# A change to a kernel

A Trainium2 kernel in Tile. Each change is traced through the code before it is run; then its result is given, and at the end why.

## The inputs

From the reference program:

~~~python
D_MODEL = 1024
BATCH = 1
SEQ = 1024
DEPTH = 1
DIFF_HEADS = 4
DIFF_HEAD_DIM = 64
DIFF_V_DIM = 2 * DIFF_HEAD_DIM
DIFF_QK_W = DIFF_HEADS * 2 * DIFF_HEAD_DIM
DIFF_V_W = DIFF_HEADS * DIFF_V_DIM
RET_HEADS = 4
RET_QK_DIM = 128
RET_V_DIM = 128
RET_QK_W = RET_HEADS * RET_QK_DIM
RET_V_W = RET_HEADS * RET_V_DIM
RET_CHUNK = 128
Q_BLOCK = 128
ROPE_THETA = 10000.0
NORM_EPS = 1e-6
D_MIX = DIFF_V_W + RET_V_W
IN_WIDTHS = [DIFF_QK_W, DIFF_QK_W, DIFF_V_W, DIFF_V_W, RET_QK_W, RET_QK_W, RET_V_W, RET_V_W]
D_IN_PROJ = sum(IN_WIDTHS)
IN_SPLITS = [int(v) for v in np.cumsum(IN_WIDTHS)[:-1]]
kernel_name = "hybrid_diffattn_retention_block"
_drawn_inputs = setup_inputs
def setup_inputs(seed: int = 0) -> dict:
    key = jax.random.key(seed)
    ks = jax.random.split(key, 12)
    x = jax.random.normal(ks[0], (BATCH, SEQ, D_MODEL), jnp.float32)
    offsets = jax.random.randint(ks[1], (BATCH, 1), 0, 4096, dtype=jnp.int32)
    positions = (offsets + jnp.arange(SEQ, dtype=jnp.int32)[None, :]).astype(jnp.int32)
    norm_pre_w = 1.0 + 0.01 * jax.random.normal(ks[2], (DEPTH, D_MODEL), jnp.float32)
    w_in = jax.random.normal(ks[3], (DEPTH, D_MODEL, D_IN_PROJ), jnp.float32) * D_MODEL ** -0.5
    lambda_q1 = 0.1 * jax.random.normal(ks[4], (DEPTH, DIFF_HEAD_DIM), jnp.float32)
    lambda_k1 = 0.1 * jax.random.normal(ks[5], (DEPTH, DIFF_HEAD_DIM), jnp.float32)
    lambda_q2 = 0.1 * jax.random.normal(ks[6], (DEPTH, DIFF_HEAD_DIM), jnp.float32)
    lambda_k2 = 0.1 * jax.random.normal(ks[7], (DEPTH, DIFF_HEAD_DIM), jnp.float32)
    diff_subln_w = 1.0 + 0.01 * jax.random.normal(ks[8], (DEPTH, DIFF_V_DIM), jnp.float32)
    w_out = jax.random.normal(ks[9], (DEPTH, D_MIX, D_MODEL), jnp.float32) * D_MIX ** -0.5
    norm_post_w = 1.0 + 0.01 * jax.random.normal(ks[10], (DEPTH, D_MODEL), jnp.float32)
    return {"x": x, "positions": positions, "norm_pre_w": norm_pre_w, "w_in": w_in,
            "lambda_q1": lambda_q1, "lambda_k1": lambda_k1, "lambda_q2": lambda_q2, "lambda_k2": lambda_k2,
            "diff_subln_w": diff_subln_w, "w_out": w_out, "norm_post_w": norm_post_w}
def setup_inputs(seed=0):
    import zlib
    import numpy as np
    out = dict(_drawn_inputs(seed))
    spreads = {}
    factors = {'norm_pre_w': 3.758,
     'lambda_k1': 4.007,
     'lambda_q2': 4.249,
     'diff_subln_w': 8.0,
     'norm_post_w': 8.0}
    for name, (base, spread) in spreads.items():
        noise = np.random.default_rng([zlib.crc32(name.encode()), seed]).standard_normal(out[name].shape)
        drawn = base * np.exp(spread * noise) if base else spread * noise
        out[name] = __import__('jax').numpy.asarray(drawn.astype(out[name].dtype))
    for name, factor in factors.items():
        out[name] = (out[name] * factor).astype(out[name].dtype)
    return out
~~~

## The kernel

This version passes the check below.

~~~python
import math
from contextlib import ExitStack
import numpy as np
import concourse.bass as bass
import concourse.tile as tile
from concourse import mybir
from concourse.masks import make_identity
F32 = mybir.dt.float32
F32R = mybir.dt.float32r
BF16 = mybir.dt.bfloat16
I32 = mybir.dt.int32
AF = mybir.ActivationFunctionType
ALU = mybir.AluOpType
AX = mybir.AxisListType
PSUM = bass.MemoryType.PSUM
DRAM = bass.MemoryType.DRAM
P = 128
S = 1024
D = 1024
NT = S // P
KT = D // P
H = 4
EPS = 1e-6
THETA = 10000.0
LAM_INIT = 0.8 - 0.6 * math.exp(0.0)
NEG = -1e30
C_FREQ = 0
C_QSC = 64
C_VSC = 72
C_OSC = C_VSC + 32
C_RSC = C_OSC + 32
NCST = C_RSC + 32
HEADS = [0, 4, 1, 5, 2, 6, 3, 7]
ORDER = [(0, 0), (1, 0), (0, 1), (1, 1), (2, 0), (2, 1), (3, 0), (3, 1),
         (4, 0), (4, 1), (5, 0), (6, 0), (6, 1), (5, 1), (7, 0), (7, 1)]
def shape_constants():
    c = np.zeros((P, NCST), np.float64)
    c[:, C_FREQ:C_FREQ + 64] = THETA ** (-np.arange(64) / 64.0)
    t = np.arange(S).reshape(NT, P).T
    for h in range(H):
        g = 1.0 - 2.0 ** (-5.0 - h)
        c[:, C_VSC + h * NT:C_VSC + (h + 1) * NT] = g ** (-(t + 1.0)) * 128.0 ** -0.5
        c[:, C_OSC + h * NT:C_OSC + (h + 1) * NT] = g ** (t + 1.0)
        c[:, C_RSC + h * NT:C_RSC + (h + 1) * NT] = g ** (t + 1.0) * 128.0 ** -0.5
    c[:64, C_QSC] = 64.0 ** -0.5
    c[64:, C_QSC] = 1.0
    return c.astype(np.float32)
def two_pi_parts():
    from fractions import Fraction
    inv = Fraction(1) / Fraction(
        "6.28318530717958647692528676655900576839433879875021164194988918461563281257")
    def turn(power):
        t = inv * power
        t -= round(t)
        return t
    def part(t, bits):
        q = Fraction(round(t * 2 ** bits), 2 ** bits)
        return float(q), t - q
    a = turn(2 ** 16)
    a1, r = part(a, 8)
    a2, r = part(r, 16)
    a3 = float(r)
    b = turn(2 ** 4)
    b1, r = part(b, 12)
    b2 = float(r)
    return a1, a2, a3, b1, b2, float(inv)
def body(ctx, tc, x, pos, wpk, wout, vecs, npre, npost, subln, cst, out):
    nc = tc.nc
    def opener(stack):
        return lambda name, bufs, **kw: stack.enter_context(tc.tile_pool(name=name, bufs=bufs, **kw))
    pool = opener(ctx)
    const = pool("const", 1)
    sm_ = pool("sm_", 4)
    sqp = pool("sqp", 2)
    upool = pool("upool", 1)
    whi = pool("whi", 8)
    wlo = pool("wlo", 8)
    wraw = pool("wraw", 4)
    gen = pool("gen", 6)
    rp = pool("rp", 2)
    yp = pool("yp", 2)
    vgp = pool("vgp", 3)
    dram = pool("dram", 1, space=DRAM)
    ps_j = pool("ps_j", 2, space=PSUM)
    ps_s = pool("ps_s", 3, space=PSUM)
    ps_m = pool("ps_m", 3, space=PSUM)
    def pj():
        return ps_j.tile([P, 512], F32, tag="pj", name="pj")
    def pm():
        return ps_m.tile([P, 512], F32, tag="pm", name="pm")
    def g2k(name):
        return gen.tile([P, 512], F32, tag="g", name=name)
    cs = const.tile([P, NCST], F32, name="cs")
    ident = const.tile([P, P], F32, name="ident")
    make_identity(nc, ident)
    mask = const.tile([P, 512], F32, name="mask")
    tri = const.tile([P, P], F32, name="tri")
    sub = const.tile([P, 1], F32, name="sub")
    halves = const.tile([P, 2], F32, name="halves")
    nc.gpsimd.memset(halves, -0.5)
    def rsqrt(dst, src, more):
        nc.vector.tensor_scalar(dst, src, more, None, op0=ALU.add)
        nc.gpsimd.tensor_tensor(dst, dst, halves[:, 0:dst.shape[-1]], op=ALU.pow)
    NB = 16
    lo_turn = [0]
    def split_lo(dst, full, hi):
        lo_turn[0] += 1
        eng = nc.vector if lo_turn[0] % 4 in (2, 3) else nc.gpsimd
        eng.tensor_tensor(dst, full, hi.bitcast(F32), op=ALU.subtract)
    def load_chunk(b, c, staging=None):
        raw = (staging or wraw).tile([P, 2, 256], F32, tag="raw", name="raw")
        nc.sync.dma_start(raw, wpk[b, :, 2 * c:2 * c + 2, :])
        hi = whi.tile([P, 2, 256], F32R, tag="whi", name="whi")
        nc.scalar.copy(hi, raw)
        lo = wlo.tile([P, 2, 256], F32R, tag="wlo", name="wlo")
        split_lo(lo, raw, hi)
        return hi, lo
    def load_block(b):
        return [load_chunk(b, c) for c in range(4)]
    def weight(parts, kt):
        return tuple(part[:, kt % 2, :] for part in parts[kt // 2])
    HT = S // 2
    uh = [upool.tile([P, KT, HT], F32R, tag=f"uh{i}", name=f"uh{i}") for i in range(2)]
    ul = [upool.tile([P, KT, HT], F32R, tag=f"ul{i}", name=f"ul{i}") for i in range(2)]
    cosE = const.tile([P, NT, 64], F32, name="cosE")
    sinE = const.tile([P, NT, 64], F32, name="sinE")
    cosD = const.tile([P, S], F32, name="cosD")
    sinD = const.tile([P, S], F32, name="sinD")
    nlam = const.tile([P, 1], F32, name="nlam")
    def angles(tp, posi):
        a1, a2, a3, b1, b2, inv = two_pi_parts()
        n = NT * 64
        posf = tp.tile([P, NT], F32, name="posf")
        nc.vector.tensor_copy(posf, posi)
        ang = tp.tile([P, n], F32, name="ang")
        for t in range(NT):
            nc.vector.tensor_scalar(ang[:, t * 64:(t + 1) * 64], cs[:, C_FREQ:C_FREQ + 64],
                                    posf[:, t:t + 1], None, op0=ALU.mult)
        M16 = 1.5 * 2.0 ** 39
        M4 = 1.5 * 2.0 ** 27
        M0 = 1.5 * 2.0 ** 23
        def rnd(dst, src, m):
            nc.vector.tensor_scalar(dst, src, m, m, op0=ALU.add, op1=ALU.subtract)
        def frac(dst, src, tmp):
            rnd(tmp, src, M0)
            nc.vector.tensor_tensor(dst, src, tmp, op=ALU.subtract)
        A = tp.tile([P, n], F32, name="A")
        B = tp.tile([P, n], F32, name="B")
        C = tp.tile([P, n], F32, name="C")
        acc = tp.tile([P, n], F32, name="acc")
        t1 = tp.tile([P, n], F32, name="t1")
        t2 = tp.tile([P, n], F32, name="t2")
        rnd(A, ang, M16)
        nc.vector.tensor_tensor(C, ang, A, op=ALU.subtract)
        rnd(B, C, M4)
        nc.vector.tensor_tensor(C, C, B, op=ALU.subtract)
        nc.vector.tensor_scalar(acc, A, a3 * 2.0 ** -16, None, op0=ALU.mult)
        nc.vector.scalar_tensor_tensor(acc, B, b2 * 2.0 ** -4, acc, op0=ALU.mult, op1=ALU.add)
        for src, k in ((A, a1 * 2.0 ** -16), (A, a2 * 2.0 ** -16), (B, b1 * 2.0 ** -4)):
            nc.vector.tensor_scalar(t1, src, k, None, op0=ALU.mult)
            frac(t1, t1, t2)
            nc.vector.tensor_tensor(acc, acc, t1, op=ALU.add)
        nc.vector.scalar_tensor_tensor(acc, C, inv, acc, op0=ALU.mult, op1=ALU.add)
        frac(acc, acc, t2)
        nc.vector.tensor_scalar(t1, acc, 0.25, None, op0=ALU.add)
        frac(t1, t1, t2)
        scale = 6.2831845
        for src, eo, dd in ((t1, cosE, cosD), (acc, sinE, sinD)):
            v = src.rearrange("p (t f) -> p t f", f=64)
            nc.scalar.activation(eo, v, AF.Sin, scale=scale)
        for eo, dd, bufs in ((cosE, cosD, (A, B)), (sinE, sinD, (C, t2))):
            for half in range(2):
                sD = bufs[half].rearrange("p (t g f) -> p t g f", t=4, g=4)
                ev = eo[:, half * 4:(half + 1) * 4, :].rearrange("p t (f two) -> p t f two", two=2)[:, :, :, 0]
                for g in range(4):
                    nc.vector.tensor_copy(sD[:, :, g, :], ev)
                ps = pm()
                for q in range(4):
                    nc.tensor.transpose(ps[:, q * P:(q + 1) * P],
                                        sD[:, q, :, :].rearrange("p g f -> p (g f)"), ident)
                nc.scalar.activation(dd[:, half * 512:(half + 1) * 512], ps, AF.Copy,
                                     scale=cs[:, C_QSC:C_QSC + 1])
    def lambdas(tp):
        lv = tp.tile([P, 256], F32, name="lv")
        nc.sync.dma_start(lv, vecs)
        pr = tp.tile([P, 2, 64], F32, name="pr")
        l4 = lv.rearrange("p (a b f) -> p a b f", a=2, b=2)
        nc.vector.tensor_tensor(pr, l4[:, :, 0, :], l4[:, :, 1, :], op=ALU.mult)
        sm = tp.tile([P, 2], F32, name="sm")
        nc.vector.tensor_reduce(sm, pr, axis=AX.X, op=ALU.add)
        ex = tp.tile([P, 2], F32, name="ex")
        nc.scalar.activation(ex, sm, AF.Exp)
        nc.vector.tensor_tensor(nlam, ex[:, 1:2], ex[:, 0:1], op=ALU.subtract)
        nc.vector.tensor_scalar(nlam, nlam, -LAM_INIT, None, op0=ALU.add)
    def load_x(xin, t):
        xt = xin.tile([P, D], F32, tag="xt", name="xt")
        rows = slice(t * P, (t + 1) * P)
        if t == 0:
            nc.sync.dma_start(xt[:, 0:512], x[rows, 0:512])
            nc.scalar.dma_start(xt[:, 512:], x[rows, 512:])
        else:
            nc.sync.dma_start(xt, x[rows, :])
        return xt
    def norm_tile(xp, t, xt, npw):
        xu = xp.tile([P, D], F32, tag="xu", name="xu")
        ms = xp.tile([P, 2], F32, tag="ms", name="ms")
        rs = xp.tile([P, 1], F32, tag="rs", name="rs")
        if t == 0:
            for i in range(2):
                sl = slice(i * 512, (i + 1) * 512)
                nc.scalar.activation(xu[:, sl], xt[:, sl], AF.Square, scale=1.0 / math.sqrt(D),
                                     accum_out=ms[:, i:i + 1])
            nc.vector.tensor_scalar(ms[:, 0:1], ms[:, 0:1], EPS, None, op0=ALU.add)
            rsqrt(rs, ms[:, 1:2], ms[:, 0:1])
        else:
            nc.scalar.activation(xu, xt, AF.Square, scale=1.0 / math.sqrt(D), accum_out=ms[:, 0:1])
            rsqrt(rs, ms[:, 0:1], EPS)
        for sl in (slice(0, 512), slice(512, D)) if t == 0 else (slice(0, D),):
            nc.vector.scalar_tensor_tensor(xu[:, sl], xt[:, sl], rs, npw[:, sl], op0=ALU.mult, op1=ALU.mult)
        cols = slice(t % 4 * P, (t % 4 + 1) * P)
        for g in range(2):
            ps = pm()
            for q in range(4):
                kt = g * 4 + q
                nc.tensor.transpose(ps[:, q * P:(q + 1) * P], xu[:, kt * P:(kt + 1) * P], ident)
            pv = ps.rearrange("p (k c) -> p k c", k=4)
            hs = uh[t // 4][:, g * 4:(g + 1) * 4, cols]
            nc.scalar.copy(hs, pv)
            nc.vector.tensor_tensor(ul[t // 4][:, g * 4:(g + 1) * 4, cols], pv, hs.bitcast(F32),
                                    op=ALU.subtract)
    def proj_rows(w, t2):
        ps = pj()
        for j in range(2):
            t = 2 * t2 + j
            dst = ps[:, j * 256:(j + 1) * 256]
            cols = slice(t % 4 * P, (t % 4 + 1) * P)
            for kt in range(KT):
                wh, wl = weight(w, kt)
                a = uh[t // 4][:, kt, cols]
                b = ul[t // 4][:, kt, cols]
                nc.tensor.matmul(dst, lhsT=a, rhs=wh, start=(kt == 0 and j == 0), stop=False)
                nc.tensor.matmul(dst, lhsT=a, rhs=wl, start=False, stop=False)
                nc.tensor.matmul(dst, lhsT=b, rhs=wh, start=False, stop=(kt == KT - 1 and j == 1))
        return ps.rearrange("p (j f) -> p j f", j=2)
    def proj_cols(w, f, half):
        ps = pj()
        for kt in range(KT):
            wh, wl = weight(w, kt)
            wh = wh[:, f * P:(f + 1) * P]
            wl = wl[:, f * P:(f + 1) * P]
            nc.tensor.matmul(ps, lhsT=wh, rhs=uh[half][:, kt, :], start=(kt == 0), stop=False)
            nc.tensor.matmul(ps, lhsT=wh, rhs=ul[half][:, kt, :], start=False, stop=False)
            nc.tensor.matmul(ps, lhsT=wl, rhs=uh[half][:, kt, :], start=False, stop=(kt == KT - 1))
        return ps
    def values_gates(st, w, t2):
        if t2 == 0:
            st["v"] = vgp.tile([P, NT, P], F32, tag="v", name="v")
            st["g"] = vgp.tile([P, NT, P], F32, tag="gt", name="gt")
        v, gt = st["v"], st["g"]
        ps = proj_rows(w, t2)
        sl = slice(2 * t2, 2 * t2 + 2)
        if st["h"] < H:
            nc.scalar.copy(v[:, sl, :], ps[:, :, 0:P])
        else:
            for j in range(2):
                c = C_VSC + (st["h"] - H) * NT + 2 * t2 + j
                nc.scalar.activation(v[:, 2 * t2 + j, :], ps[:, j, 0:P], AF.Copy, scale=cs[:, c:c + 1])
        th = rp.tile([P, 2, P], F32, tag="th", name="th")
        nc.scalar.activation(th, ps[:, :, P:2 * P], AF.Tanh, scale=0.5)
        nc.vector.scalar_tensor_tensor(gt[:, sl, :], th, 1.0, ps[:, :, P:2 * P],
                                       op0=ALU.add, op1=ALU.mult)
    ydram = dram.tile([S, 7 * P], F32, name="ydram")
    yrows = {}
    def emit_y(st, t, o_ps, tot):
        hh, gt = st["h"], st["g"]
        if hh == 7:
            y = yrows[t][:, 7 * P:]
        else:
            if t % 2 == 0:
                st["y"] = yp.tile([P, 2, P], F32, tag="y", name="y")
            y = st["y"][:, t % 2, :]
        nc.vector.scalar_tensor_tensor(y, o_ps, tot, gt[:, t, :], op0=ALU.mult, op1=ALU.mult)
        if hh < 7 and t % 2 == 1:
            dst = ydram[(t - 1) * P:(t + 1) * P, hh * P:(hh + 1) * P].rearrange("(j p) f -> p j f", j=2)
            nc.sync.dma_start(dst, st["y"])
    dp = {}
    def mv(dst, src):
        nc.sync.dma_start(dst.bitcast(F32), src.bitcast(F32))
    def diff_qk(st, w, g):
        half, f = g // 2, g % 2
        if g == 0:
            st["q"] = dp["stk"].tile([P, 2, 2, S], F32R, tag="qs", name="qs")
            st["k"] = dp["stk"].tile([P, 2, 2, S], F32R, tag="ks", name="ks")
        sl = slice(half * HT, (half + 1) * HT)
        c, s = cosD[:, sl], sinD[:, sl]
        ps = proj_cols(w, f, half)
        if f == 0:
            st["o1"], st["m4"] = g2k("o1"), g2k("m4")
            nc.vector.tensor_tensor(st["o1"], ps, c, op=ALU.mult)
            nc.vector.tensor_tensor(st["m4"], ps, s, op=ALU.mult)
            return
        o1, m4, m2, o2 = st["o1"], st["m4"], g2k("m2"), g2k("o2")
        nc.vector.tensor_tensor(m2, ps, s, op=ALU.mult)
        nc.vector.tensor_tensor(o2, ps, c, op=ALU.mult)
        nc.vector.tensor_tensor(o1, o1, m2, op=ALU.subtract)
        nc.gpsimd.tensor_tensor(o2, o2, m4, op=ALU.add)
        hi = dp["rot"].tile([P, 2, HT], F32R, tag="rhi", name="rhi")
        lo = dp["rot"].tile([P, 2, HT], F32R, tag="rlo", name="rlo")
        for r, o in enumerate((o1, o2)):
            nc.scalar.copy(hi[:, r, :], o)
            split_lo(lo[:, r, :], o, hi[:, r, :])
        for u in range(2):
            for b in range(4):
                rows = slice(b * 32, (b + 1) * 32)
                q0, k0 = u * 32, 64 + u * 32
                sq = hi if b < 2 else lo
                sk = hi if b % 2 == 0 else lo
                mv(st["k"][rows, u, :, sl], sk[k0:k0 + 32, :, :])
                mv(st["q"][rows, u, :, sl], sq[q0:q0 + 32, :, :])
    def diff_scores(st, i):
        n = (i + 1) * P
        pieces = [(0, n)] if n <= 512 else [(0, n // 2), (n // 2, n // 2)]
        np_ = len(pieces)
        probs, sums = [], []
        for u in range(2):
            nm = sm_.tile([P, 2], F32, tag="nm", name="nm")
            banks = []
            for b, (k0, kn) in enumerate(pieces):
                last = b == np_ - 1
                sp = ps_s.tile([P, 512], F32, tag="sc", name="sc")
                for r in range(2):
                    nc.tensor.matmul(sp[:, 0:kn], lhsT=st["q"][:, u, r, i * P:(i + 1) * P],
                                     rhs=st["k"][:, u, r, k0:k0 + kn], start=(r == 0), stop=(r == 1))
                if last:
                    nc.vector.tensor_tensor_reduce(
                        out=sp[:, 0:kn], in0=sp[:, 0:kn], in1=mask[:, 512 - kn:], scale=-1.0,
                        scalar=nm[:, 0:1] if b else -NEG, op0=ALU.add, op1=ALU.min,
                        accum_out=nm[:, b:b + 1])
                else:
                    nc.vector.tensor_reduce(nm[:, 0:1], sp[:, 0:kn], axis=AX.X, op=ALU.max, negate=True)
                banks.append(sp)
            p = dp["pp"].tile([P, S], F32, tag="p", name="p")
            ss = sm_.tile([P, 2], F32, tag=f"ss{u}", name="ss")
            for b, (k0, kn) in enumerate(pieces):
                nc.scalar.activation(p[:, k0:k0 + kn], banks[b][:, 0:kn], AF.Exp,
                                     scale=-1.0 if b == np_ - 1 else 1.0,
                                     bias=nm[:, np_ - 1:np_], accum_out=ss[:, b:b + 1])
            if np_ == 2:
                nc.vector.tensor_tensor(ss[:, 0:1], ss[:, 0:1], ss[:, 1:2], op=ALU.add)
            probs.append(p)
            sums.append(ss[:, 0:1])
        p1, p2 = probs
        s1, s2 = sums
        r2 = sm_.tile([P, 1], F32, tag="r2", name="r2")
        nc.vector.reciprocal(r2, s2)
        cn = sm_.tile([P, 1], F32, tag="cn", name="cn")
        nc.vector.scalar_tensor_tensor(cn, r2, s1, nlam, op0=ALU.mult, op1=ALU.mult)
        nc.vector.scalar_tensor_tensor(p1[:, 0:n], p2[:, 0:n], cn, p1[:, 0:n],
                                       op0=ALU.mult, op1=ALU.add)
        e1 = sm_.tile([P, 1], F32, tag="e1", name="e1")
        nc.vector.scalar_tensor_tensor(e1, s1, EPS, s1, op0=ALU.mult, op1=ALU.mult)
        st["p", i] = (p1, e1)
    def head_ms(o_ps, ms, scale):
        sq = sqp.tile([P, P], F32, tag="sq", name="sq")
        nc.scalar.activation(sq, o_ps, AF.Square, scale=scale, accum_out=ms)
    def diff_values(st, i):
        p1, e1 = st.pop(("p", i))
        v = st["v"]
        o_ps = pm()
        for j0 in range(0, i + 1, 4):
            nb = min(4, i + 1 - j0)
            tp_ = pm()
            for j in range(nb):
                nc.tensor.transpose(tp_[:, j * P:(j + 1) * P],
                                    p1[:, (j0 + j) * P:(j0 + j + 1) * P], ident)
            at = dp["atp"].tile([P, 512], F32, tag="at", name="at")
            nc.scalar.copy(at[:, 0:nb * P], tp_[:, 0:nb * P])
            for j in range(nb):
                nc.tensor.matmul(o_ps[:, 0:P], lhsT=at[:, j * P:(j + 1) * P], rhs=v[:, j0 + j, :],
                                 start=(j0 + j == 0), stop=(j0 + j == i))
        ms = sm_.tile([P, 1], F32, tag="ms", name="ms")
        head_ms(o_ps[:, 0:P], ms, 1.0 / math.sqrt(P))
        tot = sm_.tile([P, 1], F32, tag="tot", name="tot")
        rsqrt(tot, ms, e1)
        emit_y(st, i, o_ps[:, 0:P], tot)
    def ret_qk(st, w, t2):
        ps = proj_rows(w, t2)
        rows = g2k("rows").rearrange("p (j a b f) -> p j a b f", j=2, a=2, b=2)
        A = g2k("rA").rearrange("p (j a b f) -> p j a b f", j=2, a=2, b=2)
        B = g2k("rB").rearrange("p (j a b f) -> p j a b f", j=2, a=2, b=2)
        for j in range(2):
            t = 2 * t2 + j
            x4 = ps[:, j, :].rearrange("p (a b f) -> p a b f", a=2, b=2)
            cb = cosE[:, t, :].unsqueeze(1).unsqueeze(1).broadcast_to([P, 2, 2, 64])
            sb = sinE[:, t, :].unsqueeze(1).unsqueeze(1).broadcast_to([P, 2, 2, 64])
            nc.vector.tensor_tensor(A[:, j], x4, cb, op=ALU.mult)
            nc.vector.tensor_tensor(B[:, j], x4, sb, op=ALU.mult)
        nc.gpsimd.tensor_tensor(rows[:, :, :, 0, :], A[:, :, :, 0, :], B[:, :, :, 1, :], op=ALU.subtract)
        nc.gpsimd.tensor_tensor(rows[:, :, :, 1, :], A[:, :, :, 1, :], B[:, :, :, 0, :], op=ALU.add)
        st["rows", t2] = rows
    def ret_chunks(st, t2):
        h = st["h"] - H
        rows, v = st.pop(("rows", t2)), st["v"]
        tp_ = pm()
        for j in range(2):
            for a in range(2):
                nc.tensor.transpose(tp_[:, (2 * j + a) * P:(2 * j + a + 1) * P],
                                    rows[:, j, a].rearrange("p b f -> p (b f)"), ident)
        qk = g2k("qkT").rearrange("p (j a c) -> p j a c", j=2, a=2)
        nc.scalar.copy(qk.rearrange("p j a c -> p (j a c)"), tp_)
        bank = pm().rearrange("p (a j c) -> p a j c", a=2, j=2)
        for j in range(2):
            nc.tensor.matmul(bank[:, 0, j, :], lhsT=qk[:, j, 1, :], rhs=qk[:, j, 0, :], start=True, stop=True)
        states = [st.get("R")]
        for j in range(2):
            t = 2 * t2 + j
            if t < NT - 1:
                nc.tensor.matmul(bank[:, 1, j, :], lhsT=rows[:, j, 1].rearrange("p b f -> p (b f)"),
                                 rhs=v[:, t, :], start=True, stop=True)
        sT = rp.tile([P, 2, P], F32, tag="sT", name="sT")
        nc.vector.tensor_tensor(sT, bank[:, 0], tri.unsqueeze(1).broadcast_to([P, 2, P]), op=ALU.mult)
        for j in range(2):
            t = 2 * t2 + j
            if t < NT - 1:
                R = rp.tile([P, P], F32, tag="rR", name="rR")
                if t == 0:
                    nc.vector.tensor_copy(R, bank[:, 1, j, :])
                else:
                    nc.vector.tensor_tensor(R, states[-1], bank[:, 1, j, :], op=ALU.add)
                states.append(R)
        st["R"] = states[-1]
        o_ps = pm()
        for j in range(2):
            t = 2 * t2 + j
            o = o_ps[:, j * P:(j + 1) * P]
            if t > 0:
                nc.tensor.matmul(o, lhsT=qk[:, j, 0, :], rhs=states[j], start=True, stop=False)
            nc.tensor.matmul(o, lhsT=sT[:, j, :], rhs=v[:, t, :], start=(t == 0), stop=True)
        ms = sm_.tile([P, 2], F32, tag="ms2", name="ms2")
        c0 = C_OSC + h * NT + 2 * t2
        c1 = C_RSC + h * NT + 2 * t2
        for j in range(2):
            head_ms(o_ps[:, j * P:(j + 1) * P], ms[:, j:j + 1], cs[:, c1 + j:c1 + j + 1])
        tot = sm_.tile([P, 2], F32, tag="tot2", name="tot2")
        rsqrt(tot, ms, EPS)
        nc.gpsimd.tensor_tensor(tot, tot, cs[:, c0:c0 + 2], op=ALU.mult)
        for j in range(2):
            emit_y(st, 2 * t2 + j, o_ps[:, j * P:(j + 1) * P], tot[:, j:j + 1])
    fp = {}
    wo = {"s": const.tile([P, 1], F32, name="wos")}
    def fetch_wout(nh, ms):
        for m in ms:
            raw = wraw.tile([P, 512], F32, tag="raw", name="raw")
            nc.sync.dma_start(raw, wout[m * P:(m + 1) * P, nh * 512:(nh + 1) * 512])
            wo[nh, m] = raw
    def split_wout(nh, ms):
        for m in ms:
            if nh == 0:
                if m == 0:
                    wo["h0"] = upool.tile([P, 8, 512], F32R, tag="uh0", name="woh0")
                    wo["l0"] = upool.tile([P, 8, 512], F32R, tag="ul0", name="wol0")
                wh, wl = wo["h0"][:, m, :], wo["l0"][:, m, :]
            else:
                wh = whi.tile([P, 512], F32R, tag="whi", name="woh")
                wl = wlo.tile([P, 512], F32R, tag="wlo", name="wol")
            raw, sc = wo[nh, m], wo["s"] if m < H else 0.5
            nc.scalar.activation(wh, raw, AF.Copy, scale=sc)
            nc.vector.scalar_tensor_tensor(wl, raw, sc, wh.bitcast(F32), op0=ALU.mult, op1=ALU.subtract)
            wo[nh, m] = (wh, wl)
    def load_wout(nh, ms):
        for m in ms:
            fetch_wout(nh, [m])
            split_wout(nh, [m])
    def load_y(t):
        yrows[t] = fp["y"].tile([P, D], F32, tag="yt", name="yt")
        nc.sync.dma_start(yrows[t][:, 0:7 * P], ydram[t * P:(t + 1) * P, :])
    def prep_tile(t):
        yt = yrows.pop(t)
        yh = fp["fp"].tile([P, 8, P], F32R, tag="yh", name="yh")
        yl = fp["fp"].tile([P, 8, P], F32R, tag="yl", name="yl")
        for g in range(2):
            ps = pm()
            for q in range(4):
                m = g * 4 + q
                nc.tensor.transpose(ps[:, q * P:(q + 1) * P], yt[:, m * P:(m + 1) * P], ident)
            pv = ps.rearrange("p (k c) -> p k c", k=4)
            nc.scalar.copy(yh[:, g * 4:(g + 1) * 4, :], pv)
            nc.vector.tensor_tensor(yl[:, g * 4:(g + 1) * 4, :], pv,
                                    yh[:, g * 4:(g + 1) * 4, :].bitcast(F32), op=ALU.subtract)
        fp[t] = (yh, yl)
    def out_tile(t):
        rows = slice(t * P, (t + 1) * P)
        yh, yl = fp.pop(t)
        xt = fp["fp"].tile([P, D], F32, tag="xt2", name="xt2")
        nc.sync.dma_start(xt, x[rows, :])
        ob = fp["fp"].tile([P, D], F32, tag="ob", name="ob")
        sq = fp["fp"].tile([P, 512], F32, tag="osq", name="osq")
        ms = sm_.tile([P, 2], F32, tag="ms2", name="ms2")
        for nh in range(2):
            op = pj() if t % 2 else ps_s.tile([P, 512], F32, tag="sc", name="op")
            for m in range(8):
                wh, wl = wo[nh, m]
                nc.tensor.matmul(op, lhsT=yh[:, m, :], rhs=wh, start=(m == 0), stop=False)
                nc.tensor.matmul(op, lhsT=yh[:, m, :], rhs=wl, start=False, stop=False)
                nc.tensor.matmul(op, lhsT=yl[:, m, :], rhs=wh, start=False, stop=(m == 7))
            sl = slice(nh * 512, (nh + 1) * 512)
            nc.scalar.activation(sq, op, AF.Square, scale=1.0 / math.sqrt(D), accum_out=ms[:, nh:nh + 1])
            if nh == 0:
                nc.vector.tensor_scalar(ms[:, 0:1], ms[:, 0:1], EPS, None, op0=ALU.add)
            nc.vector.tensor_tensor(ob[:, sl], op, fp["npo"][:, sl], op=ALU.mult)
        tot = sm_.tile([P, 1], F32, tag="tot", name="tot")
        rsqrt(tot, ms[:, 1:2], ms[:, 0:1])
        for nh in range(2):
            sl = slice(nh * 512, (nh + 1) * 512)
            nc.vector.scalar_tensor_tensor(ob[:, sl], ob[:, sl], tot, xt[:, sl], op0=ALU.mult, op1=ALU.add)
            nc.sync.dma_start(out[rows, sl], ob[:, sl])
    heads = [{"h": hh} for hh in HEADS]
    blocks = {}
    def main_group(b, g):
        n, part = ORDER[b]
        st = heads[n]
        if g == (0 if b else 2) and b + 1 < NB:
            blocks[b + 1] = load_block(b + 1)
        w = blocks[b]
        if part == 0:
            values_gates(st, w, g)
        elif st["h"] < H:
            diff_qk(st, w, g)
        else:
            ret_qk(st, w, g)
        if g == 3:
            blocks.pop(b)
    with tc.tile_pool(name="xin", bufs=4) as xin, tc.tile_pool(name="xp", bufs=2) as xp, tc.tile_pool(name="tp", bufs=1) as tp:
        npw = tp.tile([P, D], F32, name="npw")
        xts = {0: load_x(xin, 0)}
        nc.sync.dma_start(npw, npre.partition_broadcast(P))
        norm_tile(xp, 0, xts.pop(0), npw)
        blocks[0] = [load_chunk(0, c, xin) for c in range(2)]
        xts[1] = load_x(xin, 1)
        blocks[0] += [load_chunk(0, c, xin) for c in range(2, 4)]
        xts[2], xts[3] = load_x(xin, 2), load_x(xin, 3)
        for t in range(NT):
            if t:
                norm_tile(xp, t, xts.pop(t), npw)
            if t + 4 < NT:
                xts[t + 4] = load_x(xin, t + 4)
            if t % 2:
                main_group(0, t // 2)
        nc.sync.dma_start(cs, cst)
        posi = xp.tile([P, D], I32, tag="xu", name="posi")[:, 0:NT]
        nc.sync.dma_start(posi, pos)
        nc.sync.dma_start(sub, subln)
        nc.vector.tensor_scalar(wo["s"], sub, 0.5 * (1.0 - LAM_INIT), None, op0=ALU.mult)
        nc.gpsimd.memset(mask, 0.0)
        nc.gpsimd.affine_select(out=mask, in_=mask, compare_op=ALU.is_ge, fill=NEG, base=512 - P,
                                pattern=[[-1, 512]], channel_multiplier=1)
        nc.gpsimd.memset(tri, 1.0)
        nc.gpsimd.affine_select(out=tri, in_=tri, compare_op=ALU.is_ge, fill=0.0, base=0,
                                pattern=[[1, P]], channel_multiplier=-1)
        angles(tp, posi)
        lambdas(tp)
    dstack = ExitStack()
    dpool = opener(dstack)
    dp["stk"] = dpool("stk", 1)
    dp["rot"] = dpool("rot", 1)
    dp["pp"] = dpool("pp", 3)
    dp["atp"] = dpool("atp", 3)
    def attend(i):
        def go(d):
            if i < NT:
                diff_scores(d, i)
            if i:
                diff_values(d, i - 1)
        return go
    def after(b, g, fn):
        side.setdefault(4 * b + g, []).append(fn)
    side = {}
    where = {hp: b for b, hp in enumerate(ORDER)}
    for n, st in enumerate(heads):
        if st["h"] < H:
            b = where[n, 1] + 1
            for i in range(NT + 1):
                after(b, min(i, 7), lambda f=attend(i), st=st: f(st))
        elif st["h"] != 7:
            b = where[n, 1]
            for t2 in range(4):
                after(b, t2 + 2, lambda st=st, t2=t2: ret_chunks(st, t2))
    for b, (n, part) in enumerate(ORDER[:-1]):
        for g in range(4):
            if b:
                main_group(b, g)
            for fn in side.pop(4 * b + g, []):
                fn()
    assert not side
    dstack.close()
    b = len(ORDER) - 1
    r = heads[7]
    with tc.tile_pool(name="fp", bufs=2) as fpool, tc.tile_pool(name="fy", bufs=4) as fy, \
            tc.tile_pool(name="fc", bufs=1) as fc:
        fp["fp"], fp["y"] = fpool, fy
        fp["npo"] = fc.tile([P, D], F32, name="npo")
        nc.sync.dma_start(fp["npo"], npost.partition_broadcast(P))
        def last_chunks(t2):
            load_y(2 * t2)
            load_y(2 * t2 + 1)
            ret_chunks(r, t2)
        main_group(b, 0)
        load_wout(1, range(0, 4))
        main_group(b, 1)
        last_chunks(0)
        load_wout(0, range(8))
        fetch_wout(1, range(4, 8))
        main_group(b, 2)
        last_chunks(1)
        main_group(b, 3)
        prep_tile(0)
        split_wout(1, range(4, 8))
        for t in range(NT):
            if t + 1 < NT:
                prep_tile(t + 1)
            if t in (1, 3):
                last_chunks((t + 3) // 2)
            out_tile(t)
def pack(inputs):
    w = np.asarray(inputs["w_in"])[0]
    blocks = []
    d = np.arange(P)
    for n, part in ORDER:
        hh = HEADS[n]
        if hh < H:
            base = P * hh
            vg = np.concatenate([1024 + base + d, 1536 + base + d])
            x1 = np.concatenate([o + base + 64 * c + np.arange(32) for o in (0, 512) for c in (0, 1)])
            qk = np.concatenate([x1, x1 + 32])
        else:
            base = P * (hh - H)
            vg = np.concatenate([3072 + base + d, 3584 + base + d])
            qk = np.concatenate([2048 + base + d, 2560 + base + d])
        blocks.append(qk if part else vg)
    wpk = np.stack([w[:, c].reshape(KT, P, 256).transpose(1, 0, 2) for c in blocks])
    vecs = np.stack([np.asarray(inputs[k])[0] for k in
                     ("lambda_q1", "lambda_k1", "lambda_q2", "lambda_k2")]).reshape(1, 256)
    return {
        "x": np.ascontiguousarray(np.asarray(inputs["x"])[0]),
        "pos": np.ascontiguousarray(np.asarray(inputs["positions"])[0].reshape(NT, P).T),
        "wpk": np.ascontiguousarray(wpk),
        "wout": np.ascontiguousarray(np.asarray(inputs["w_out"])[0]),
        "vecs": np.ascontiguousarray(np.broadcast_to(vecs, (P, 256))),
        "npre": np.ascontiguousarray(np.asarray(inputs["norm_pre_w"])[0]),
        "npost": np.ascontiguousarray(np.asarray(inputs["norm_post_w"])[0]),
        "subln": np.ascontiguousarray(np.asarray(inputs["diff_subln_w"])[0].reshape(P, 1)),
        "cst": shape_constants(),
    }
def build(arrays):
    import concourse.bacc as bacc
    nc = bacc.Bacc("TRN2", target_bir_lowering=False, num_devices=1, dynamic_dma_scratch_size=512)
    aps = [nc.dram_tensor(f"in_{k}", a.shape, mybir.dt.from_np(a.dtype), kind="ExternalInput").ap()
           for k, a in arrays.items()]
    o = nc.dram_tensor("out_0", (S, D), F32, kind="ExternalOutput").ap()
    with tile.TileContext(nc, schedule_with_timeline_sim=True) as tc, ExitStack() as ctx:
        body(ctx, tc, *aps, o)
    return nc
def kernel(**inputs):
    from concourse.bass_utils import run_bass_kernel_spmd
    arrays = pack(inputs)
    nc = build(arrays)
    r = run_bass_kernel_spmd(nc, [{f"in_{k}": a for k, a in arrays.items()}], core_ids=[0])
    return r.results[0]["out_0"].reshape(1, S, D)
~~~

## The check

Each version is built for the chip and then run in the instruction-level simulator with its race detector on. The run must end, and the outputs must be finite and agree with the reference within bounds. A version can fail by a data race, a semaphore race, a deadlock, NaN or inf, wrong values, a read of memory that it has not written, or a refusal by the build. The simulator fills memory that was never written with NaN and refuses most reads of bytes that still belong to an earlier tile. Tile gives a tile its slot at its first write; tiles of one tag take their slots in the order in which the code first writes them, while other ready work may be reordered; a deadlock over slots is found when the kernel is built. The race detector takes semaphore waits and drains, with what follows from them, as order. Queue order serves between TensorE's matmuls and transposes, except in the row-tile case below; on another engine it does not order a compute instruction's write after an earlier compute instruction's read, whatever the distance. It also counts as data races, when nothing orders them, two engines on one PSUM bank and 32-partition quadrant, reads included; two matmuls from different row tiles of one tiling mode into one bank and quadrant; and two Pool instructions in which different Q7 cores both read or both write the same 16 partitions, the cores being counted from each operand's start partition. A wait on an engine's compute instruction covers its earlier compute instructions. Most reads of SBUF or PSUM bytes last written under another tensor's name are refused, padding included.

## Change 1, to the kernel above

~~~diff
--- before.py
+++ after.py
@@ -64,7 +64,7 @@
     b1, r = part(b, 12)
     b2 = float(r)
     return a1, a2, a3, b1, b2, float(inv)
-def body(ctx, tc, x, pos, wpk, wout, vecs, npre, npost, subln, cst, out):
+def body(ctx, tc, x, xt_in, pos, wpk, wout, vecs, npre, npost, subln, cst, out):
     nc = tc.nc
     def opener(stack):
         return lambda name, bufs, **kw: stack.enter_context(tc.tile_pool(name=name, bufs=bufs, **kw))
@@ -90,13 +90,13 @@
         return ps_m.tile([P, 512], F32, tag="pm", name="pm")
     def g2k(name):
         return gen.tile([P, 512], F32, tag="g", name=name)
-    cs = const.tile([P, NCST], F32, name="cs")
+    rsc = const.tile([P, H * NT], F32, name="rsc")
     ident = const.tile([P, P], F32, name="ident")
     make_identity(nc, ident)
     mask = const.tile([P, 512], F32, name="mask")
     tri = const.tile([P, P], F32, name="tri")
     sub = const.tile([P, 1], F32, name="sub")
-    halves = const.tile([P, 2], F32, name="halves")
+    halves = const.tile([P, NT], F32, name="halves")
     nc.gpsimd.memset(halves, -0.5)
     def rsqrt(dst, src, more):
         nc.vector.tensor_scalar(dst, src, more, None, op0=ALU.add)
@@ -107,8 +107,8 @@
         lo_turn[0] += 1
         eng = nc.vector if lo_turn[0] % 4 in (2, 3) else nc.gpsimd
         eng.tensor_tensor(dst, full, hi.bitcast(F32), op=ALU.subtract)
-    def load_chunk(b, c, staging=None):
-        raw = (staging or wraw).tile([P, 2, 256], F32, tag="raw", name="raw")
+    def load_chunk(b, c):
+        raw = wraw.tile([P, 2, 256], F32, tag="raw", name="raw")
         nc.sync.dma_start(raw, wpk[b, :, 2 * c:2 * c + 2, :])
         hi = whi.tile([P, 2, 256], F32R, tag="whi", name="whi")
         nc.scalar.copy(hi, raw)
@@ -122,12 +122,17 @@
     HT = S // 2
     uh = [upool.tile([P, KT, HT], F32R, tag=f"uh{i}", name=f"uh{i}") for i in range(2)]
     ul = [upool.tile([P, KT, HT], F32R, tag=f"ul{i}", name=f"ul{i}") for i in range(2)]
+    rs = const.tile([P, NT], F32, name="rs")
+    rsh = const.tile([P, NT], F32, name="rsh")
+    vsc = const.tile([P, H, NT], F32, name="vsc")
+    osc = const.tile([P, H, NT], F32, name="osc")
+    npw = const.tile([P, KT], F32, name="npw")
     cosE = const.tile([P, NT, 64], F32, name="cosE")
     sinE = const.tile([P, NT, 64], F32, name="sinE")
     cosD = const.tile([P, S], F32, name="cosD")
     sinD = const.tile([P, S], F32, name="sinD")
     nlam = const.tile([P, 1], F32, name="nlam")
-    def angles(tp, posi):
+    def angles(tp, posi, cs):
         a1, a2, a3, b1, b2, inv = two_pi_parts()
         n = NT * 64
         posf = tp.tile([P, NT], F32, name="posf")
@@ -168,6 +173,7 @@
         for src, eo, dd in ((t1, cosE, cosD), (acc, sinE, sinD)):
             v = src.rearrange("p (t f) -> p t f", f=64)
             nc.scalar.activation(eo, v, AF.Sin, scale=scale)
+            nc.vector.tensor_tensor(eo, eo, rs.unsqueeze(2).broadcast_to([P, NT, 64]), op=ALU.mult)
         for eo, dd, bufs in ((cosE, cosD, (A, B)), (sinE, sinD, (C, t2))):
             for half in range(2):
                 sD = bufs[half].rearrange("p (t g f) -> p t g f", t=4, g=4)
@@ -192,43 +198,35 @@
         nc.scalar.activation(ex, sm, AF.Exp)
         nc.vector.tensor_tensor(nlam, ex[:, 1:2], ex[:, 0:1], op=ALU.subtract)
         nc.vector.tensor_scalar(nlam, nlam, -LAM_INIT, None, op0=ALU.add)
-    def load_x(xin, t):
-        xt = xin.tile([P, D], F32, tag="xt", name="xt")
-        rows = slice(t * P, (t + 1) * P)
-        if t == 0:
-            nc.sync.dma_start(xt[:, 0:512], x[rows, 0:512])
-            nc.scalar.dma_start(xt[:, 512:], x[rows, 512:])
-        else:
-            nc.sync.dma_start(xt, x[rows, :])
-        return xt
-    def norm_tile(xp, t, xt, npw):
-        xu = xp.tile([P, D], F32, tag="xu", name="xu")
-        ms = xp.tile([P, 2], F32, tag="ms", name="ms")
-        rs = xp.tile([P, 1], F32, tag="rs", name="rs")
-        if t == 0:
-            for i in range(2):
-                sl = slice(i * 512, (i + 1) * 512)
-                nc.scalar.activation(xu[:, sl], xt[:, sl], AF.Square, scale=1.0 / math.sqrt(D),
-                                     accum_out=ms[:, i:i + 1])
-            nc.vector.tensor_scalar(ms[:, 0:1], ms[:, 0:1], EPS, None, op0=ALU.add)
-            rsqrt(rs, ms[:, 1:2], ms[:, 0:1])
-        else:
-            nc.scalar.activation(xu, xt, AF.Square, scale=1.0 / math.sqrt(D), accum_out=ms[:, 0:1])
-            rsqrt(rs, ms[:, 0:1], EPS)
-        for sl in (slice(0, 512), slice(512, D)) if t == 0 else (slice(0, D),):
-            nc.vector.scalar_tensor_tensor(xu[:, sl], xt[:, sl], rs, npw[:, sl], op0=ALU.mult, op1=ALU.mult)
-        cols = slice(t % 4 * P, (t % 4 + 1) * P)
-        for g in range(2):
-            ps = pm()
-            for q in range(4):
-                kt = g * 4 + q
-                nc.tensor.transpose(ps[:, q * P:(q + 1) * P], xu[:, kt * P:(kt + 1) * P], ident)
-            pv = ps.rearrange("p (k c) -> p k c", k=4)
-            hs = uh[t // 4][:, g * 4:(g + 1) * 4, cols]
-            nc.scalar.copy(hs, pv)
-            nc.vector.tensor_tensor(ul[t // 4][:, g * 4:(g + 1) * 4, cols], pv, hs.bitcast(F32),
-                                    op=ALU.subtract)
-    def proj_rows(w, t2):
+    def load_u(xin, half, k0, kn):
+        xk = xin.tile([P, 2, HT], F32, tag="xk", name="xk")
+        nc.sync.dma_start(xk[:, 0:kn, :], xt_in[:, k0:k0 + kn, half * HT:(half + 1) * HT])
+        for j in range(kn):
+            kt = k0 + j
+            hs, sc = uh[half][:, kt, :], npw[:, kt:kt + 1]
+            nc.scalar.activation(hs, xk[:, j, :], AF.Copy, scale=sc)
+            nc.vector.scalar_tensor_tensor(ul[half][:, kt, :], xk[:, j, :], sc, hs.bitcast(F32),
+                                           op0=ALU.mult, op1=ALU.subtract)
+    def mean_squares(xp, ms, t):
+        xr = xp.tile([P, D], F32, tag="xr", name="xr")
+        nc.sync.dma_start(xr, x[t * P:(t + 1) * P, :])
+        sq = xp.tile([P, D], F32, tag="xsq", name="xsq", bufs=1)
+        nc.scalar.activation(sq, xr, AF.Square, scale=1.0 / math.sqrt(D), accum_out=ms[:, t:t + 1])
+    def proj_rows(w, t2s, banks):
+        for kt in range(KT):
+            wh, wl = weight(w, kt)
+            for t2, ps in zip(t2s, banks):
+                for j in range(2):
+                    t = 2 * t2 + j
+                    dst = ps[:, j * 256:(j + 1) * 256]
+                    cols = slice(t % 4 * P, (t % 4 + 1) * P)
+                    a = uh[t // 4][:, kt, cols]
+                    b = ul[t // 4][:, kt, cols]
+                    nc.tensor.matmul(dst, lhsT=a, rhs=wh, start=(kt == 0 and j == 0), stop=False)
+                    nc.tensor.matmul(dst, lhsT=a, rhs=wl, start=False, stop=False)
+                    nc.tensor.matmul(dst, lhsT=b, rhs=wh, start=False, stop=(kt == KT - 1 and j == 1))
+        return [ps.rearrange("p (j f) -> p j f", j=2) for ps in banks]
+    def proj_rows_nested(w, t2):
         ps = pj()
         for j in range(2):
             t = 2 * t2 + j
@@ -252,22 +250,20 @@
             nc.tensor.matmul(ps, lhsT=wh, rhs=ul[half][:, kt, :], start=False, stop=False)
             nc.tensor.matmul(ps, lhsT=wl, rhs=uh[half][:, kt, :], start=False, stop=(kt == KT - 1))
         return ps
-    def values_gates(st, w, t2):
-        if t2 == 0:
+    def values_gates(st, w, t2, ps=None):
+        if "v" not in st:
             st["v"] = vgp.tile([P, NT, P], F32, tag="v", name="v")
             st["g"] = vgp.tile([P, NT, P], F32, tag="gt", name="gt")
         v, gt = st["v"], st["g"]
-        ps = proj_rows(w, t2)
-        sl = slice(2 * t2, 2 * t2 + 2)
-        if st["h"] < H:
-            nc.scalar.copy(v[:, sl, :], ps[:, :, 0:P])
-        else:
-            for j in range(2):
-                c = C_VSC + (st["h"] - H) * NT + 2 * t2 + j
-                nc.scalar.activation(v[:, 2 * t2 + j, :], ps[:, j, 0:P], AF.Copy, scale=cs[:, c:c + 1])
+        if ps is None:
+            ps = proj_rows_nested(w, t2)
         th = rp.tile([P, 2, P], F32, tag="th", name="th")
-        nc.scalar.activation(th, ps[:, :, P:2 * P], AF.Tanh, scale=0.5)
-        nc.vector.scalar_tensor_tensor(gt[:, sl, :], th, 1.0, ps[:, :, P:2 * P],
+        for j in range(2):
+            t = 2 * t2 + j
+            sc = rs[:, t:t + 1] if st["h"] < H else vsc[:, st["h"] - H, t:t + 1]
+            nc.scalar.activation(v[:, t, :], ps[:, j, 0:P], AF.Copy, scale=sc)
+            nc.scalar.activation(th[:, j, :], ps[:, j, P:2 * P], AF.Tanh, scale=rsh[:, t:t + 1])
+        nc.vector.scalar_tensor_tensor(gt[:, 2 * t2:2 * t2 + 2, :], th, 1.0, ps[:, :, P:2 * P],
                                        op0=ALU.add, op1=ALU.mult)
     ydram = dram.tile([S, 7 * P], F32, name="ydram")
     yrows = {}
@@ -382,9 +378,10 @@
         head_ms(o_ps[:, 0:P], ms, 1.0 / math.sqrt(P))
         tot = sm_.tile([P, 1], F32, tag="tot", name="tot")
         rsqrt(tot, ms, e1)
+        nc.gpsimd.tensor_tensor(tot, tot, rs[:, i:i + 1], op=ALU.mult)
         emit_y(st, i, o_ps[:, 0:P], tot)
     def ret_qk(st, w, t2):
-        ps = proj_rows(w, t2)
+        ps = proj_rows_nested(w, t2)
         rows = g2k("rows").rearrange("p (j a b f) -> p j a b f", j=2, a=2, b=2)
         A = g2k("rA").rearrange("p (j a b f) -> p j a b f", j=2, a=2, b=2)
         B = g2k("rB").rearrange("p (j a b f) -> p j a b f", j=2, a=2, b=2)
@@ -437,13 +434,12 @@
                 nc.tensor.matmul(o, lhsT=qk[:, j, 0, :], rhs=states[j], start=True, stop=False)
             nc.tensor.matmul(o, lhsT=sT[:, j, :], rhs=v[:, t, :], start=(t == 0), stop=True)
         ms = sm_.tile([P, 2], F32, tag="ms2", name="ms2")
-        c0 = C_OSC + h * NT + 2 * t2
-        c1 = C_RSC + h * NT + 2 * t2
-        for j in range(2):
-            head_ms(o_ps[:, j * P:(j + 1) * P], ms[:, j:j + 1], cs[:, c1 + j:c1 + j + 1])
+        c1 = h * NT + 2 * t2
+        for j in range(2):
+            head_ms(o_ps[:, j * P:(j + 1) * P], ms[:, j:j + 1], rsc[:, c1 + j:c1 + j + 1])
         tot = sm_.tile([P, 2], F32, tag="tot2", name="tot2")
         rsqrt(tot, ms, EPS)
-        nc.gpsimd.tensor_tensor(tot, tot, cs[:, c0:c0 + 2], op=ALU.mult)
+        nc.gpsimd.tensor_tensor(tot, tot, osc[:, h, 2 * t2:2 * t2 + 2], op=ALU.mult)
         for j in range(2):
             emit_y(st, 2 * t2 + j, o_ps[:, j * P:(j + 1) * P], tot[:, j:j + 1])
     fp = {}
@@ -519,7 +515,7 @@
     def main_group(b, g):
         n, part = ORDER[b]
         st = heads[n]
-        if g == (0 if b else 2) and b + 1 < NB:
+        if g == 0 and b + 1 < NB:
             blocks[b + 1] = load_block(b + 1)
         w = blocks[b]
         if part == 0:
@@ -530,26 +526,41 @@
             ret_qk(st, w, g)
         if g == 3:
             blocks.pop(b)
-    with tc.tile_pool(name="xin", bufs=4) as xin, tc.tile_pool(name="xp", bufs=2) as xp, tc.tile_pool(name="tp", bufs=1) as tp:
-        npw = tp.tile([P, D], F32, name="npw")
-        xts = {0: load_x(xin, 0)}
-        nc.sync.dma_start(npw, npre.partition_broadcast(P))
-        norm_tile(xp, 0, xts.pop(0), npw)
-        blocks[0] = [load_chunk(0, c, xin) for c in range(2)]
-        xts[1] = load_x(xin, 1)
-        blocks[0] += [load_chunk(0, c, xin) for c in range(2, 4)]
-        xts[2], xts[3] = load_x(xin, 2), load_x(xin, 3)
-        for t in range(NT):
-            if t:
-                norm_tile(xp, t, xts.pop(t), npw)
-            if t + 4 < NT:
-                xts[t + 4] = load_x(xin, t + 4)
-            if t % 2:
-                main_group(0, t // 2)
+    with tc.tile_pool(name="xin", bufs=4) as xin, tc.tile_pool(name="xp", bufs=4) as xp, tc.tile_pool(name="tp", bufs=1) as tp:
+        nc.scalar.dma_start(npw, npre)
+        w0 = []
+        for c in range(4):
+            if c == 0:
+                load_u(xin, 0, 0, 1)
+                w0.append(load_chunk(0, c))
+                load_u(xin, 0, 1, 1)
+            else:
+                w0.append(load_chunk(0, c))
+                load_u(xin, 0, 2 * c, 2)
+        blocks[0] = w0
+        first = proj_rows(w0, [0, 1], [pj(), pj()])
+        for c in range(4):
+            load_u(xin, 1, 2 * c, 2)
+        second = proj_rows(w0, [2, 3], [pm(), pm()])
+        cs = tp.tile([P, NCST], F32, name="cs")
         nc.sync.dma_start(cs, cst)
-        posi = xp.tile([P, D], I32, tag="xu", name="posi")[:, 0:NT]
+        nc.sync.dma_start(rsc, cst[:, C_RSC:C_RSC + H * NT])
+        posi = tp.tile([P, NT], I32, name="posi")
         nc.sync.dma_start(posi, pos)
         nc.sync.dma_start(sub, subln)
+        blocks[1] = load_block(1)
+        ms = tp.tile([P, NT], F32, name="xms")
+        for t in range(NT):
+            mean_squares(xp, ms, t)
+            if t % 4 == 3:
+                rsqrt(rs[:, t - 3:t + 1], ms[:, t - 3:t + 1], EPS)
+        nc.vector.tensor_scalar(rsh, rs, 0.5, None, op0=ALU.mult)
+        rsb = rs.unsqueeze(1).broadcast_to([P, H, NT])
+        for dst, c in ((vsc, C_VSC), (osc, C_OSC)):
+            nc.vector.tensor_tensor(dst, cs[:, c:c + H * NT].rearrange("p (h t) -> p h t", h=H), rsb, op=ALU.mult)
+        for t2, ps in enumerate(first + second):
+            values_gates(heads[0], w0, t2, ps)
+        blocks.pop(0)
         nc.vector.tensor_scalar(wo["s"], sub, 0.5 * (1.0 - LAM_INIT), None, op0=ALU.mult)
         nc.gpsimd.memset(mask, 0.0)
         nc.gpsimd.affine_select(out=mask, in_=mask, compare_op=ALU.is_ge, fill=NEG, base=512 - P,
@@ -557,7 +568,7 @@
         nc.gpsimd.memset(tri, 1.0)
         nc.gpsimd.affine_select(out=tri, in_=tri, compare_op=ALU.is_ge, fill=0.0, base=0,
                                 pattern=[[1, P]], channel_multiplier=-1)
-        angles(tp, posi)
+        angles(tp, posi, cs)
         lambdas(tp)
     dstack = ExitStack()
     dpool = opener(dstack)
@@ -642,11 +653,12 @@
                      ("lambda_q1", "lambda_k1", "lambda_q2", "lambda_k2")]).reshape(1, 256)
     return {
         "x": np.ascontiguousarray(np.asarray(inputs["x"])[0]),
+        "xt": np.ascontiguousarray(np.asarray(inputs["x"])[0].T.reshape(KT, P, S).transpose(1, 0, 2)),
         "pos": np.ascontiguousarray(np.asarray(inputs["positions"])[0].reshape(NT, P).T),
         "wpk": np.ascontiguousarray(wpk),
         "wout": np.ascontiguousarray(np.asarray(inputs["w_out"])[0]),
         "vecs": np.ascontiguousarray(np.broadcast_to(vecs, (P, 256))),
-        "npre": np.ascontiguousarray(np.asarray(inputs["norm_pre_w"])[0]),
+        "npre": np.ascontiguousarray(np.asarray(inputs["norm_pre_w"])[0].reshape(KT, P).T),
         "npost": np.ascontiguousarray(np.asarray(inputs["norm_post_w"])[0]),
         "subln": np.ascontiguousarray(np.asarray(inputs["diff_subln_w"])[0].reshape(P, 1)),
         "cst": shape_constants(),
~~~

### Trace

1. The diff in order.
   - `body` gains `xt_in`. Const `cs` becomes `rsc` [128,32]; `halves` grows to [128,8].
   - `load_chunk` loses `staging`, so every raw chunk uses `wraw` tag `raw`.
   - New const tiles are `rs`, `rsh`, `vsc`, `osc`, `npw`. `angles` takes `cs` and multiplies cosE and sinE by `rs`.
   - `load_x` and `norm_tile` go; `load_u` and `mean_squares` come in, with tags `xk` (4 slots), `xr` (4) and `xsq` (1).
   - `proj_rows` becomes kt-outer over several banks; the old form is `proj_rows_nested`.
   - `values_gates` accepts a ready `ps` and scales per token.
   - `diff_values` multiplies `tot` by `rs`; `ret_chunks` uses `rsc` and `osc`.
   - `main_group` prefetches only at g == 0. The prologue is rewritten, and `pack` adds `xt` and reshapes `npre`.

2. Input binding. `build` makes one tensor per dict entry in order: x, xt, pos, wpk and so on. `body` takes x, xt_in, pos, wpk in the same order. For `xt`, `x.T` is [1024,1024], reshaped to (8,128,1024) and transposed to [128,8,1024], so element [p,kt,s] is x[s, kt*128+p]. `wpk` uses `reshape(KT, P, 256).transpose(1, 0, 2)`, the same channel order, and `npre` becomes [p,kt] likewise. The contraction indices agree.

3. `load_u`. The first trip (0,0,1) writes `xk[:, 0:1, :]` and reads only j=0, so the unwritten half of that slot is never read. The trip (0,1,1) fills kt=1; then c=1,2,3 fill kt 2-3, 4-5, 6-7. Half 1 runs c=0..3 and fills all eight. ScalarE writes `hs` as Copy with the per-partition scale `npw[:, kt:kt+1]`; VectorE writes x*sc minus hs. All operands are in SBUF from partition 0. `npw` is filled by the scalar-queue DMA before its first read, and Tile supplies that wait. Every byte of uh and ul has a writer.

4. Do the PSUM groups in `proj_rows` survive kt-outer interleaving? For one bank at kt=0, j=0 the first matmul has `start=True`; columns 0-255 are written and the whole bank's bits clear. At j=1 the start is False, so columns 256-511 meet clear bits and overwrite. At kt=3 both halves add. At kt=7 the j=1 matmul ends with stop. No second start occurs in that bank. The Trainium skill's PSUM page says a first-matmul flag clears the whole bank's bits and a later matmul without it overwrites where the bit is clear, which is exactly what is needed. The two interleaved groups lie in different banks, since every [128,512] fp32 tile fills one.

5. Could bank slots deadlock? `first` takes both `pj` slots and `second` takes two of three `pm` slots. All four wait for `values_gates`, which needs `rs` and `vsc`. Those need `xr`, `cs` and VectorE/Pool work, and no PSUM. The next `pm` writer is the transposes in `angles`, and the next `pj` writer is `diff_qk` in block 1; both follow the releases in code order. No cycle forms.

6. Weight slots. Block 0 takes four `whi` and four `wlo`; `blocks[1]` takes the other four of eight. The four `raw` slots recycle after the split of each earlier chunk, which depends only on loads. Block 2 is loaded at `main_group(1, 0)` and waits on block 0's matmuls, all issued in the prologue. The loop skips `main_group` at b=0, so block 0 is not repeated, and `blocks[1]` exists when needed because the prologue loads it.

7. RMS statistics. t=0 writes ms column 0, t=3 completes columns 0-3, then `rsqrt(rs[:, 0:4], ms[:, 0:4], EPS)`; t=7 completes 4-7. `halves[:, 0:4]` lies within the eight columns set. `rsh` and `rsb` read all of `rs` afterwards. `xr` is released after its Square; `xsq` has one slot written by ScalarE only, and Tile orders its reuse. `bufs=1` is an argument of `tile()` here; the printed lines do not settle its handling.

8. Is the missing normalisation restored exactly once everywhere? Diff v uses `rs`; retention v uses VSC*rs. Tanh gets 0.5*rs. `gt` holds (tanh+1) times the unscaled gate, so one rs is owed: `diff_values` multiplies `tot` by `rs[:, i:i+1]`, and retention multiplies by `osc` = OSC*rs. Query and key rotations are linear in cos and sin, and cosE[p,t,f] times rs[p,t] scales token t*128+p. cosD and sinD are transposed from the scaled eo, because the multiply stands before the copies, so columns carry the token's rs. The head RMS uses `rsc`, the unscaled RSC, and sees correctly scaled o. Every path balances, and EPS keeps its place.

9. Is any use of the removed const `cs` left? `angles` takes it as an argument for C_FREQ and C_QSC; VSC and OSC are read in the prologue inside its pool's lifetime. `ret_chunks` uses `rsc`, loaded from `cst[:, C_RSC:C_RSC + 32]`, a column range ending at 168 = NCST. `posi` now has its own int32 tile, filled by DMA before `posf`.

10. New Pool and VectorE operands. Pool multiplies `tot` in place by SBUF columns; both operands start at partition 0, so each core keeps its own partitions. It follows the Pool pow on the same tile, and Tile tracks the read after write. The `eo` multiply is elementwise in place with an identical access pattern, so the skill's VectorE hazard for partly overlapping operands does not apply. PSUM is not touched by Pool.

11. Space. The prologue pools go from about 52 KiB to about 53 KiB: xk 16, xp 20, tp about 17. The later attention pools need 32+8+12+6 = 58 KiB over the same base, and const shrinks. The peak is not raised. PSUM stays at 2+3+3 = 8 banks.

12. Weighing up. No step found a fault. The riskiest new access is the interleaved accumulation in `proj_rows`, closed by `start=(kt == 0 and j == 0)`, one clear per bank ahead of all others. Next is the deferred rs, closed by the multiplications on `tot` and `osc`. The forecast is that the version passes, with residual doubt over the `tile()` keyword and numeric bounds.

Verdict before the run: it passes the check (chance of passing: 86 in 100).

### Result

The version passed the check. It also gave the right result on a Trainium2 chip.

## Why change 1 passed

A near version was refused by the build:

~~~text
ValueError: Not enough space for pool "atp" with 6 kb per partition, max_allocated=0 in MemoryType.SB. There was 5.96875 kb per partition left
  Pool allocated at kernel.py:70
  line 676, in kernel: nc = build(arrays)
  line 670, in build: with tile.TileContext(nc, schedule_with_timeline_sim=True) as tc, ExitStack() as ctx:
~~~

From that version to this one:

~~~diff
--- before.py
+++ after.py
@@ -91,5 +91,5 @@
     def g2k(name):
         return gen.tile([P, 512], F32, tag="g", name=name)
-    cs = const.tile([P, NCST], F32, name="cs")
+    rsc = const.tile([P, H * NT], F32, name="rsc")
     ident = const.tile([P, P], F32, name="ident")
     make_identity(nc, ident)
@@ -133,5 +133,5 @@
     sinD = const.tile([P, S], F32, name="sinD")
     nlam = const.tile([P, 1], F32, name="nlam")
-    def angles(tp, posi):
+    def angles(tp, posi, cs):
         a1, a2, a3, b1, b2, inv = two_pi_parts()
         n = NT * 64
@@ -435,7 +435,7 @@
             nc.tensor.matmul(o, lhsT=sT[:, j, :], rhs=v[:, t, :], start=(t == 0), stop=True)
         ms = sm_.tile([P, 2], F32, tag="ms2", name="ms2")
-        c1 = C_RSC + h * NT + 2 * t2
-        for j in range(2):
-            head_ms(o_ps[:, j * P:(j + 1) * P], ms[:, j:j + 1], cs[:, c1 + j:c1 + j + 1])
+        c1 = h * NT + 2 * t2
+        for j in range(2):
+            head_ms(o_ps[:, j * P:(j + 1) * P], ms[:, j:j + 1], rsc[:, c1 + j:c1 + j + 1])
         tot = sm_.tile([P, 2], F32, tag="tot2", name="tot2")
         rsqrt(tot, ms, EPS)
@@ -543,5 +543,7 @@
             load_u(xin, 1, 2 * c, 2)
         second = proj_rows(w0, [2, 3], [pm(), pm()])
+        cs = tp.tile([P, NCST], F32, name="cs")
         nc.sync.dma_start(cs, cst)
+        nc.sync.dma_start(rsc, cst[:, C_RSC:C_RSC + H * NT])
         posi = tp.tile([P, NT], I32, name="posi")
         nc.sync.dma_start(posi, pos)
@@ -567,5 +569,5 @@
         nc.gpsimd.affine_select(out=tri, in_=tri, compare_op=ALU.is_ge, fill=0.0, base=0,
                                 pattern=[[1, P]], channel_multiplier=-1)
-        angles(tp, posi)
+        angles(tp, posi, cs)
         lambdas(tp)
     dstack = ExitStack()
~~~

The place that could most easily have broken is SBUF space when `dp["atp"] = dpool("atp", 3)` opens, on top of `const`, `upool`, the weight pools and `stk`, `rot`, `pp`. The pool needs three slots of 2 KiB, 6 KiB per partition. The near version had 5.96875 KiB left, 32 bytes too few, and the build refused it.

It kept all of `cs` in `const`, for the whole kernel: NCST = 168 floats, 672 bytes. This version keeps only `rsc = const.tile([P, H * NT], F32, name="rsc")`, 32 floats, 128 bytes, and puts `cs` in `tp`, which is closed before `atp` opens. That frees 544 bytes, leaving 6,656 bytes, or 6.5 KiB, for 6 KiB.

The shorter life of `cs` is safe. `angles(tp, posi, cs)`, `vsc` and `osc` read it while `tp` is open. Only the RSC columns are read later, and `rsc` has its own DMA from `cst[:, C_RSC:C_RSC + H * NT]`; `c1 = h * NT + 2 * t2` drops the old offset to match.

The deciding rule, that a pool must fit what is left when it is allocated, comes from the message. The original kernel also kept `cs` in `const`, but without the 352 bytes of `rs`, `rsh`, `vsc`, `osc` and `npw`.

The trace in hindsight. The forecast was right. Steps 4, 8 and 9 carry the values, but step 11, on the deciding risk, only says "const shrinks" and never adds up the bytes left; the spare is 512.

Step 5 is false in "`diff_qk` in block 1": `ORDER[1]` is (1, 0), head 4, so `values_gates` through `proj_rows_nested` is next on `pj`. The same step is wrong that the `values_gates` calls holding those banks need `vsc`, and so `cs`: `heads[0]` is head 0, below `H`, so they take `rs` and `rsh`. Its finding of no cycle stands.

Step 11's "tp about 17" is 16.3 KiB, and its "about 53 KiB" is 52.3; its 58 KiB is right.

Step 7 left `bufs=1` open. The build settles it: four `xsq` slots would make the prologue 64.3 KiB, above the 58.5 KiB available over that base. The pass also settles the doubt over numeric bounds.

To carry over. When a change adds tiles to a pool that lives for the whole kernel, add up in bytes what remains for the last pool opened at the peak. When a table is then moved to a shorter-lived pool, check that every later read has its own filled copy and matching offsets.
